# A change to a kernel

A Trainium2 kernel in raw Bass. Each change is traced through the code before it is run; then its result is given, and at the end why.

## The inputs

From the reference program:

~~~python
D_MODEL = 2048
BATCH = 1
SEQ = 128
DEPTH = 2
DEC_BATCH = 1
DEC_SEQ = 128
PAST_LEN = 128
GRID_W = 64
N_MIXERS = 2
NA_HEADS = 16
NA_HEAD_DIM = D_MODEL // NA_HEADS
WIN_ROWS_MAX = 8
WIN_COLS = 16
Q_COL_BLOCK = 16
K_COL_BAND = Q_COL_BLOCK + WIN_COLS
CTX_Q_BLOCK = 128
SSM_D_INNER = 2 * D_MODEL
SSM_HEAD_DIM = 64
SSM_HEADS = SSM_D_INNER // SSM_HEAD_DIM
SSM_GROUPS = 8
SSM_STATE = 128
SSM_CONV = 3
SSM_CHUNK = 128
SSM_CONV_DIM = SSM_D_INNER + 2 * SSM_GROUPS * SSM_STATE
SSM_IN_DIM = SSM_D_INNER + SSM_CONV_DIM + 2 * SSM_HEADS
D_FF = 4 * D_MODEL
NORM_EPS = 1e-6
NEG_INF = -1e30
kernel_name = "hybrid_na_ssd_prefix_dit_step"
_drawn_inputs = setup_inputs
def setup_inputs(seed: int = 0) -> dict:
    key = jax.random.key(seed)
    ks = iter(jax.random.split(key, 40))
    f32 = jnp.float32
    n_attn = (DEPTH + 1) // 2
    n_ssm = DEPTH // 2
    nrm = lambda shape, s: jax.random.normal(next(ks), shape, f32) * s
    gain = lambda shape: 1.0 + nrm(shape, 0.02)
    dt0 = jnp.exp(jax.random.uniform(next(ks), (n_ssm, 2, SSM_HEADS), f32, math.log(1e-3), math.log(1e-1)))
    return {
        "x_prompt": nrm((BATCH, SEQ, D_MODEL), 1.0),
        "x_sample": nrm((DEC_BATCH, DEC_SEQ, D_MODEL), 1.0),
        "cache_attn_k": nrm((DEC_BATCH, n_attn, PAST_LEN, NA_HEADS, NA_HEAD_DIM), 1.0),
        "cache_attn_v": nrm((DEC_BATCH, n_attn, PAST_LEN, NA_HEADS, NA_HEAD_DIM), 1.0),
        "state_ssm": nrm((DEC_BATCH, n_ssm, 2, SSM_HEADS, SSM_HEAD_DIM, SSM_STATE), 0.3),
        "c": nrm((DEC_BATCH, D_MODEL), 1.0),
        "c_ctx": nrm((D_MODEL,), 1.0),
        "mod_w": nrm((DEPTH, D_MODEL, 6 * D_MODEL), 0.5 * D_MODEL ** -0.5),
        "mod_b": nrm((DEPTH, 6 * D_MODEL), 0.02),
        "norm_mix": gain((DEPTH, D_MODEL)),
        "norm_mlp": gain((DEPTH, D_MODEL)),
        "mlp_w1": nrm((DEPTH, D_MODEL, D_FF), D_MODEL ** -0.5),
        "mlp_w2": nrm((DEPTH, D_FF, D_MODEL), D_FF ** -0.5),
        "na_wqkv": nrm((n_attn, D_MODEL, 3 * D_MODEL), D_MODEL ** -0.5),
        "na_wo": nrm((n_attn, D_MODEL, D_MODEL), D_MODEL ** -0.5),
        "na_rpb": nrm((n_attn, NA_HEADS, 2 * WIN_ROWS_MAX - 1, 2 * WIN_COLS - 1), 0.1),
        "ssm_w_in": nrm((n_ssm, D_MODEL, SSM_IN_DIM), D_MODEL ** -0.5),
        "ssm_conv_w": nrm((n_ssm, SSM_CONV, SSM_CONV_DIM), SSM_CONV ** -0.5),
        "ssm_conv_b": nrm((n_ssm, SSM_CONV_DIM), 0.02),
        "ssm_dt_bias": dt0 + jnp.log(-jnp.expm1(-dt0)),
        "ssm_a_log": jnp.log(jax.random.uniform(next(ks), (n_ssm, 2, SSM_HEADS), f32, 1.0, 16.0)),
        "ssm_d": 1.0 + nrm((n_ssm, 2, SSM_HEADS), 0.1),
        "ssm_norm": gain((n_ssm, SSM_D_INNER)),
        "ssm_w_out": nrm((n_ssm, SSM_D_INNER, D_MODEL), SSM_D_INNER ** -0.5),
        "final_norm": gain((D_MODEL,)),
    }
def setup_inputs(seed=0):
    import zlib
    import numpy as np
    out = dict(_drawn_inputs(seed))
    spreads = {}
    factors = {'norm_mlp': 4.452, 'na_rpb': 8.0, 'ssm_d': 4.258, 'ssm_norm': 8.0, 'final_norm': 2.85}
    for name, (base, spread) in spreads.items():
        noise = np.random.default_rng([zlib.crc32(name.encode()), seed]).standard_normal(out[name].shape)
        drawn = base * np.exp(spread * noise) if base else spread * noise
        out[name] = __import__('jax').numpy.asarray(drawn.astype(out[name].dtype))
    for name, factor in factors.items():
        out[name] = (out[name] * factor).astype(out[name].dtype)
    return out
~~~

## The kernel

This version passes the check below. Parts that the changes do not touch are left out, as marked.

~~~python
from contextlib import ExitStack
import numpy as np
import concourse.bass as bass
from concourse import mybir
F32 = mybir.dt.float32
F32R = mybir.dt.float32r
ALU = mybir.AluOpType
ACT = mybir.ActivationFunctionType
AX = mybir.AxisListType
P = 128
D = 2048
KT = D // P
SEQ = 128
TOK = 2 * SEQ
HEADS = 16
GRID_W = 64
WIN_ROWS_MAX = 8
WIN_COLS = 16
DFF = 4 * D
D_INNER = 2 * D
SSM_HEADS = 64
SSM_GROUPS = 8
XT_TILES = D_INNER // P
XBC_TILES = XT_TILES + 2 * SSM_GROUPS
NORM_EPS = 1e-6
NEG = -1e30
CH_KT = 4
CH_N = 512
HALF = CH_KT // 2 * CH_N
# ... lines 30 to 41 stand in the diff
        chunks.append((typ, k))
        k += typ == "L"
    return chunks
MIX = [("B", 0), ("dt", 0), ("C", 0), ("x", 0), ("x", 1), ("x", 2), ("B", 1), ("x", 3), ("C", 1), ("x", 4), ("z", 0),
       ("x", 5), ("z", 1), ("x", 6), ("z", 2), ("x", 7), ("z", 3), ("z", 4), ("z", 5), ("z", 6), ("z", 7)]
SCAN0 = 5
DT0 = 2
HALVES = 2 * SSM_GROUPS
CONVS = [m for m in MIX if m[0] not in ("z", "dt")]
AFTER_NORM = ("up0_0", "mix", "up1_0")
INTO_NORM = ("wo", "down0_3", "wout", "down1_3")
def mix_tile(kind, i):
    return 4 * i + {"x": 0, "z": 0, "B": XT_TILES, "C": XT_TILES + SSM_GROUPS, "dt": XBC_TILES}[kind]
def mix_col(kind, i):
    return (0 if kind == "z" else D_INNER) + mix_tile(kind, i) * P
class Phase:
    def __init__(self, name, kind, groups, w=None, k0=0, c0=0, operand=None, width=CH_N, **more):
        self.name, self.kind, self.groups, self.n = name, kind, groups, len(groups)
        self.w, self.k0, self.c0, self.operand, self.width = w, k0, c0, operand, width
        self.more = more
        self.has_l = any(t == "L" for t, _ in groups[0])
    def col0(self, rep):
        return mix_col(*MIX[rep]) if self.kind == "mix" else (rep % 8 if self.kind == "q" else rep) * self.width
    def wid(self, rep):
        return P if self.kind == "mix" and MIX[rep][0] == "dt" else self.width
    def l_at(self, rep):
        return [c for c, (t, _) in enumerate(self.groups[rep]) if t == "L"]
def layout(ins):
    (mod_w, w1, w2, wqkv, wo, w_in, w_out) = (ins[k] for k in (
        "mod_w", "mlp_w1", "mlp_w2", "na_wqkv", "na_wo", "ssm_w_in", "ssm_w_out"))
    ph = [Phase("mod", "mod", [pat("MMMM")] * 2)]
# ... lines 73 to 94 stand in the diff
        p.T0, p.G0, p.t0 = t, g, []
        for chunks in p.groups:
            p.t0.append(t)
            t += len(chunks)
        g += p.n if p.has_l else 0
    return ph
def chunk_source(ins, p, rep, typ, q, m):
    if typ == "M":
        layer, g = MODS[m // 4]
        view = ins["mod_w"][layer].rearrange("(t p) n -> p t n", p=P)
        return view[:, 4 * (m % 4):4 * (m % 4) + 4, bass.ds(g * CH_N, CH_N)]
    view = p.w.rearrange("(t p) n -> p t n", p=P)
    return view[:, p.k0 + 4 * q:p.k0 + 4 * q + 4, bass.ds(p.c0 + p.col0(rep), p.wid(rep))]
def program(nc, ins, outs):
    ph = layout(ins)
    by_name = {p.name: p for p in ph}
    where = [(p, r, c) for p in ph for r in range(p.n) for c in range(len(p.groups[r]))]
    typ_of = [p.groups[r][c][0] for p, r, c in where]
    N_CHUNKS = len(where)
    nth = [typ_of[:T].count(typ_of[T]) for T in range(N_CHUNKS)]
    l_chunks = [T for T in range(N_CHUNKS) if typ_of[T] == "L"]
    assert typ_of.count("M") == 4 * len(MODS)
    def l_done(T):
        return 4 * sum(t == "L" for t in typ_of[:T])
    def by_block(p, rep, c):
        ls = p.l_at(rep)
        first = c == ls[0] and len(ls) == len(p.groups[rep]) and (rep or p.name not in AFTER_NORM)
# ... lines 122 to 133 stand in the diff
        p, rep, c = where[T]
        j = p.l_at(rep).index(c)
        if p.name in AFTER_NORM and rep == 0 and j < 2:
            at = 2 + j
        else:
            at, turn = turn, 1 - turn
        place_of.append(at)
        last_in.append(seen.get(at))
        seen[at] = T
    def in_gap(p, rep):
        return rep == 0 and p.name in AFTER_NORM
    def rows_behind(p, rep, j):
        done = [c for c, (t, _) in enumerate(p.groups[rep]) if t == "M" and nth[p.t0[rep] + c] % 4 == 3]
        if in_gap(p, rep):
            return rows_done(p, rep) if j == 0 else []
        return [nth[p.t0[rep] + c] // 4 for c in done if sum(t == "L" for t, _ in p.groups[rep][:c]) == j]
    def rows_done(p, rep):
        return [nth[p.t0[rep] + c] // 4 for c, (t, _) in enumerate(p.groups[rep])
                if t == "M" and nth[p.t0[rep] + c] % 4 == 3]
    ctx = ExitStack()
    with ctx:
# ... lines 155 to 157 left out
        def sb(name, shape, dt=F32, offset=None):
            at = place[0] if offset is None else offset
            size = 4
            for s in shape[1:]:
                size *= s
            if offset is None:
                place[0] = at + (size + 31) // 32 * 32
                assert place[0] <= nc.sbuf_usable_end - 32, (name, place[0])
            return nc.alloc_sbuf_tensor_at(name, shape, dt, offset=at)
# ... lines 167 to 174 left out
        HL = sb("HL", [P, KT, 2 * TOK], F32R)
        at_HID = place[0]
        HID = sb("HID", [P, KT, 2 * TOK], F32R)
        at_R = place[0]
        ROOM = sb("ROOM", [P, XBC_TILES, TOK])
        U = sb("U", [P, 4, TOK])
        PAR = sb("PAR", [P, 5, P])
# ... lines 182 to 184 left out
        modv = sb("modv", [P, 2, MOD_BLOCKS, 2])
        cond_w = sb("cond_w", [P, KT * 2 + 30])
        cond = cond_w[:, 0:KT * 2].rearrange("p (t v) -> p t v", v=2)
# ... lines 188 to 195 left out
        one = sb("one", [P, 1])
# ... lines 197 to 202 left out
        x_tok = sb("x_tok", [P, 2, D], offset=at_R)
        SQ = sb("SQ", [P, KT, TOK], offset=at_R + 16384)
        SQ0 = sb("SQ0", [P, KT, TOK], offset=at_HID)
        rows = sb("rows", [P, 5, P], offset=at_R + 32768)
        d_all = sb("d_all", [P, 2, SSM_HEADS], offset=at_ea)
        win = sb("win", [P, 2, P], offset=at_ea + 1024)
        csil = sb("csil", [P, 2, KT], offset=at_R + 40960)
        biasm = sb("biasm", [P, HEADS, P], offset=at_HID + 24576)
        qT = sb("qT", [P, KT, TOK], offset=at_R)
        kT = sb("kT", [P, KT, TOK], offset=at_R + 16384)
        vT = sb("vT", [P, KT, TOK], offset=at_R + 32768)
        ck = sb("ck", [P, D], offset=at_HL)
        cv = sb("cv", [P, D], offset=at_HL + 8192)
        v_tok = sb("v_tok", [P, 2, D], offset=at_HL + 16384)
        k_tok = sb("k_tok", [P, D], offset=at_R + 32768)
        prob = sb("prob", [P, 2, 384], offset=at_R + 40960)
        probT = sb("probT", [P, 2, 384], offset=at_R + 40960 + 3072)
        ckT = sb("ckT", [P, 3, P], offset=at_R + 40960 + 6144)
        smax = sb("smax", [P, 2, 2], offset=at_R + 40960 + 7680)
        ssum = sb("ssum", [P, 2, 2], offset=at_R + 40960 + 7712)
        dts = sb("dts", [P, 13, TOK], offset=at_HID + 16384)
        bc = [sb("bc_prompt", [P, 2, 8, P], offset=at_HID), sb("bc_sample", [P, 2, 8, P], offset=at_HID + 8192)]
        s_in = sb("s_in", [P, 4, 2 * P], offset=at_HID + 16384)
        h0T = sb("h0T", [P, 2, 512], offset=at_HID + 20480)
        xd = sb("xd", [P, 2, 512], offset=at_HID + 24576)
        xe = sb("xe", [P, 2, 512], offset=at_HID + 28672)
        cbm = sb("cbm", [P, 2, P])
        ea = sb("ea", [P, 2, 4, P], offset=at_ea)
# ... lines 231 to 243 stand in the diff
        raw_in = [sem(f"raw_in{i}") for i in range(RAW_SLOTS)]
        hi_ready = sem("hi_ready")
        lo_ready = sem("lo_ready")
        w_read = sem("w_read")
        m_read = sem("m_read")
        evac = sem("evac")
        bank_free = sem("bank_free")
        group_out = sem("group_out")
        e2_step = sem("e2_step")
        silu_out = sem("silu_out")
        m_rows_in = sem("m_rows_in")
        m_cols = sem("m_cols")
        mod_out = sem("mod_out")
        d_in, d_step, d_cols = [sem(f"d_in{j}") for j in range(2)], sem("d_step"), sem("d_cols")
# ... lines 258 to 263 left out
        act_step, dve_step = sem("act_step"), sem("dve_step")
# ... lines 265 to 269 left out
        oper_hi, oper = sem("oper_hi"), sem("oper")
# ... lines 271 to 277 left out
        pt_t, pt_in, o_ready = sem("pt_t"), sem("pt_in"), sem("o_ready")
# ... lines 279 to 290 left out
        ysq, ysq_pe, y_root, y_hi, y_op = (sem(n) for n in ("ysq", "ysq_pe", "y_root", "y_hi", "y_op"))
# ... lines 292 to 297 left out
        mix, wout = by_name["mix"], by_name["wout"]
# ... lines 299 to 304 left out
        def l_T(p, rep, j):
            return p.t0[rep] + p.l_at(rep)[j]
        def norm_next(p, rep):
            return p.name in INTO_NORM and rep == p.n - 1
        def split_ahead(k, rep):
            p = ph[k]
            if rep + 1 < p.n:
                return l_T(p, rep + 1, 0) if p.has_l else None
            return l_T(ph[k + 1], 0, 0) if k + 1 < len(ph) else None
# ... lines 314 to 317 left out
        def _(sp):
            ac_v = ac_dram.rearrange("(d h) t -> d h t", d=2)
            def load_units(h):
                if h == 0:
                    sp.wait_ge(ac_w, 16)
                g, r = h // 2, h % 2
                for d in range(2):
                    if h >= 2:
                        sp.wait_ge(unit_pe, 2 * (h - 2) + d + 1)
                    sp.dma_start(bc[r][:, d, :, :], ac_v[d:d + 1, 8 * g:8 * g + 8, r * SEQ:(r + 1) * SEQ]
                                   .to_broadcast([P, 8, SEQ])).then_inc(bc_in[r][d], 16)
            def load_ea(g):
                if g:
                    sp.wait_ge(y_sb, 2 * g)
                for d in range(2):
                    for e in range(2):
# ... lines 334 to 342 stand in the diff
                if T >= RAW_SLOTS:
                    if typ_of[T - RAW_SLOTS] == "L":
                        sp.wait_ge(lo_ready, 2 * (nth[T - RAW_SLOTS] + 1))
                    else:
                        sp.wait_ge(m_read, nth[T - RAW_SLOTS] + 1)
                n = p.wid(rep) if typ == "L" else CH_N
# ... lines 349 to 363 stand in the diff
                        load_ea(h // 2)
                    if c == 1:
                        load_units(h)
            def store_y(r, cols):
                sp.dma_start(outs[("y_prompt", "y_sample")[r]][0, :, cols], y_tok[:, r, cols]).then_inc(f_done, 16)
            sp.wait_ge(y_v, 1)
            store_y(0, slice(0, D // 2))
            sp.wait_ge(y_a, 1)
            store_y(1, slice(0, D // 2))
            for part in range(2):
                sp.wait_ge(y_v, part + 2)
                sp.wait_ge(y_a, part + 2)
                for r in range(2):
                    store_y(r, slice(D // 2 + part * D // 4, D // 2 + (part + 1) * D // 4))
            sp.wait_ge(f_done, 96)
        @block.gpsimd
        def _(pool):
# ... lines 381 to 393 left out
            pool.wait_ge(w_read, l_done(by_name["q"].t0[26]))
            pool.dma_start(tri[:, :, :], c[:, 1:3, :]).then_inc(gin, 16)
            pool.dma_start(win[:, :, :], c[:, 3:5, :]).then_inc(gin, 16)
            pool.dma_start(d_all[:, :, :], ins["ssm_d"][0:1].to_broadcast([P, 2, SSM_HEADS])).then_inc(gin, 16)
# ... lines 398 to 400 left out
            NC, NR = 2 * WIN_COLS - 1, 2 * WIN_ROWS_MAX - 1
            for rq in range(2):
                for rk in range(2):
                    src = bass.AP(rpb.tensor, (rk - rq + WIN_ROWS_MAX - 1) * NC + WIN_COLS - 1 - (GRID_W - 1),
                                  [[1, GRID_W], [NR * NC, HEADS], [1, GRID_W]])
                    pool.dma_start(biasm[rq * GRID_W:(rq + 1) * GRID_W, :, rk * GRID_W:(rk + 1) * GRID_W],
                                   src).then_inc(bin_, 16)
            pool.wait_ge(w_read, l_done(by_name["wo"].T0))
# ... lines 409 to 429 left out
            def add_squares(rep, g):
                pool.wait_ge(ysq, g + 1)
                nc.gpsimd.tensor_tensor(U[:, 0:2, :], U[:, 0:2, :], U[:, 2:4, :], ALU.add).then_inc(ssq_step, 1)
                pool.wait_ge(ssq_step, max(2 * g, 1))
                if g == 0:
                    nc.gpsimd.tensor_tensor(ssq[:, :], U[:, 0, :], U[:, 1, :], ALU.add).then_inc(ssq_sum, 1)
                    return
                nc.gpsimd.tensor_tensor(U[:, 0, :], U[:, 0, :], U[:, 1, :], ALU.add).then_inc(ssq_step, 1)
                pool.wait_ge(ssq_step, 2 * g + 1)
                pool.wait_ge(ssq_sum, g)
                nc.gpsimd.tensor_tensor(ssq[:, :], ssq[:, :], U[:, 0, :], ALU.add).then_inc(ssq_sum, 1)
# ... lines 441 to 451 left out
            pool.wait_ge(st_done[0], 16 * SSM_GROUPS)
            pool.wait_ge(st_done[1], 16 * SSM_GROUPS)
        @block.scalar
        def _(act):
            asteps = [0]
            def link(i):
                asteps[0] += 1
                i.then_inc(act_step, 1)
                act.wait_ge(act_step, asteps[0])
# ... lines 461 to 474 left out
            def square(b, p):
# ... lines 476 to 481 left out
                if p.name == "down1_3":
                    nc.scalar.activation(XG[:, 12 + b, :], X[:, 12 + b, :], ACT.Copy,
                                         scale=PAR[:, 4, 12 + b:13 + b]).then_inc(xg_a, 1)
# ... lines 485 to 489 left out
            def phase(k, beside=None):
                p = ph[k]
                for rep in range(p.n):
# ... lines 493 to 518 left out
                    gi, width = p.G0 + rep, p.wid(rep)
                    for b in range(width // P):
                        act.wait_ge(w_read, 4 * nth[l_T(p, rep, -1)] + (b + 1 if width == CH_N else 4))
# ... lines 522 to 534 left out
            def copy_rows(mg):
# ... lines 536 to 538 left out
                if mg == len(MODS) - 1:
                    act.wait_ge(st_done[0], 16 * SSM_GROUPS)
                nc.scalar.activation(m_rows[:, :], MROW[mg % 2][:, :], ACT.Copy).then_inc(m_rows_in, 1)
            def squares_before(p, rep):
                before = rep - 1 if p.kind == "mix" else len(MIX) - 1 if p.name == "wout" and rep == 0 else -1
                return MIX[before][1] if before >= 0 and MIX[before][0] == "z" else None
            norms = [0]
            def norm(layer, shift, p):
# ... lines 547 to 549 left out
                nc.scalar.activation(r_tok, STAT[:, 0:2], ACT.Sqrt, scale=1.0 / D, bias=col[:, 3:4]).then_inc(rms_root, 1)
                for t in range(4):
                    if t >= early(p):
                        split(l_T(p, 0, t))
                    for u in range(2):
                        act.wait_ge(xr_ready, 5 + 5 * k + (u + 1 if t == 0 else t + 2))
                        tiles = slice(4 * t + 2 * u, 4 * t + 2 * u + 2)
                        for j in range(4 * t + 2 * u, 4 * t + 2 * u + 2):
                            for r in range(2):
                                c = slice(r * SEQ, (r + 1) * SEQ)
                                to = HL[:, j, c] if t == 0 else SQ[:, j, c]
                                i = nc.scalar.activation(to, SQ[:, j, c], ACT.Identity, scale=modA[:, j, r:r + 1],
                                                         bias=modv[:, layer, shift + j, r:r + 1])
# ... lines 563 to 568 left out
            def first_operand(k):
                act.wait_ge(mod_ready, k + 1)
                if k == 0:
                    for u in range(2):
                        act.wait_ge(xr_ready, u + 1)
                        for j in range(2 * u, 2 * u + 2):
                            for r in range(2):
                                c = slice(r * SEQ, (r + 1) * SEQ)
                                i = nc.scalar.activation(HL[:, j, c], SQ0[:, j, c], ACT.Identity, scale=modA[:, j, r:r + 1],
                                                         bias=modv[:, 0, j, r:r + 1])
# ... lines 579 to 581 left out
                for j in range(4 * k, 4 * k + 4):
                    for r in range(2):
                        c = slice(r * SEQ, (r + 1) * SEQ)
                        i = nc.scalar.activation(SQ0[:, j, c], SQ0[:, j, c], ACT.Identity, scale=modA[:, j, r:r + 1],
                                                 bias=modv[:, 0, j, r:r + 1])
                link(i)
                nc.scalar.activation(HL[:, 4 * k:4 * k + 4, 0:TOK], SQ0[:, 4 * k:4 * k + 4, :], ACT.Copy).then_inc(oper_hi, 1)
# ... lines 589 to 605 left out
            nc.scalar.activation(r_tok, rbc[:, 2:4], ACT.Sqrt, scale=1.0 / D, bias=col[:, 3:4]).then_inc(rms_root, 1)
# ... lines 607 to 611 left out
            for rep in range(32):
# ... lines 613 to 619 left out
                for b in range(4):
                    act.wait_ge(w_read, 4 * nth[l_T(q_phase, rep, 0)] + b + 1)
# ... lines 622 to 638 left out
            def a_exp(h):
# ... lines 640 to 642 left out
                nc.scalar.activation(prob[:, h % 2, 0:128], bank[h % 2][:, 0:128], ACT.Exp,
                                     bias=smax[:, h % 2, 0:1], accum_out=ssum[:, h % 2, 0:1])
                nc.scalar.activation(prob[:, h % 2, 128:384], bank[h % 2][:, 128:384], ACT.Exp,
                                     bias=smax[:, h % 2, 1:2], accum_out=ssum[:, h % 2, 1:2]).then_inc(ex_ready, 1)
# ... lines 647 to 688 left out
            def segments(h, d):
                g, r = h // 2, h % 2
                act.wait_ge(bc_in[r][d], 16 * (g + 1))
                for e in range(8):
                    hd = d * SSM_HEADS + 8 * g + e
                    i = nc.scalar.activation(bc[r][:, d, e, :], bc[r][:, d, e, :], ACT.Relu, scale=-1.0,
                                             bias=ac_tok[:, r, hd:hd + 1])
# ... lines 696 to 713 left out
            def y_high(g):
# ... lines 715 to 717 left out
                else:
                    act.wait_ge(unit_pe, 2 * HALVES)
                    act.wait_ge(yo_pe, 2 * SSM_GROUPS)
                act.wait_ge(group_out, mix.G0 + MIX.index(("z", g)) + 1)
# ... lines 722 to 761 left out
            def beside_wout(rep, c):
# ... lines 763 to 768 left out
                if c == 6:
                    act.wait_ge(ysq_pe, 1)
                    nc.scalar.activation(rbc[:, :], STAT[:, 0:TOK], ACT.Sqrt, scale=1.0 / D_INNER,
                                         bias=col[:, 3:4]).then_inc(y_root, 1)
            phase(12, beside=beside)
            phase(13, beside=beside_wout)
            norm(1, 3 * KT, ph[14])
# ... lines 776 to 778 left out
            nc.scalar.activation(r_tok, STAT[:, 0:2], ACT.Sqrt, scale=1.0 / D, bias=col[:, 3:4]).then_inc(rms_root, 1)
            act.wait_ge(xr_ready, 21)
            nc.scalar.activation(y_tok[:, 1, 0:D // 2], y_tok[:, 1, 0:D // 2], ACT.Copy,
# ... lines 782 to 788 left out
                i.then_inc(y_a, 1)
        @block.vector
        def _(dve):
            dsteps = [0]
            e2 = [0]
            def link(i):
                dsteps[0] += 1
                i.then_inc(dve_step, 1)
                dve.wait_ge(dve_step, dsteps[0])
            def split(T):
                k = nth[T]
                for u in range(2):
# ... lines 801 to 809 stand in the diff
                dve.wait_ge(hi_ready, 2 * k + u + 1)
                s = slice(u * n, (u + 1) * n)
# ... lines 812 to 836 stand in the diff
                steps = E2_STEPS.get(p.kind, 0)
                e2_0 = e2[0]
                e2[0] += steps * p.n
                def finish(rep):
                    gi = p.G0 + rep
                    dve.wait_ge(bank_free, 4 * (gi + 2))
                    tiles = slice(4 * rep, 4 * rep + 4)
                    Uall = U[:, :, :]
                    def step(i, s):
                        i.then_inc(e2_step, 1)
                        dve.wait_ge(e2_step, e2_0 + steps * rep + s)
                    if p.kind == "q":
                        g = rep % 8
                        to = (qT if g < 4 else kT)[:, 4 * (g % 4):4 * (g % 4) + 4, :]
                        scale = float(P) ** -0.5 if g < 4 else 1.0
                        if rep < 8:
                            i = nc.vector.tensor_scalar(to, Uall, scale, None, ALU.mult)
                        else:
                            i = nc.vector.scalar_tensor_tensor(to, Uall, scale, to, ALU.mult, ALU.add)
                    elif p.kind == "v":
                        i = nc.vector.tensor_copy(vT[:, tiles, :], Uall)
                    elif p.kind == "w1":
                        step(nc.vector.scalar_tensor_tensor(Uall, Uall, 0.0, Uall, ALU.max, ALU.mult), 1)
                        step(nc.vector.tensor_copy(HID[:, tiles, 0:TOK], Uall), 2)
                        i = nc.vector.tensor_tensor(HID[:, tiles, TOK:2 * TOK], Uall, HID[:, tiles, 0:TOK],
                                                    ALU.subtract)
                    elif p.kind == "res":
# ... lines 864 to 869 left out
                def residual(rep, b):
                    layer, gate = p.more["layer"], p.more["gate"]
# ... lines 872 to 881 left out
                def sum_squares(rep):
                    dve.wait_ge(sq_ready, 7 * INTO_NORM.index(p.name) + rep)
                    i = nc.vector.tensor_tensor(SQ[:, 0:4, :], SQ[:, 0:4, :], SQ[:, 4 * rep - 4:4 * rep, :], ALU.add)
                    link(i)
                    if rep == 3:
                        nc.vector.tensor_tensor(SQ[:, 0:2, :], SQ[:, 0:2, :], SQ[:, 2:4, :], ALU.add).then_inc(sq_sum, 1)
                def times_gain(t):
                    tiles = slice(4 * t, 4 * t + 4)
                    g4 = PAR[:, 4, tiles].unsqueeze(2).to_broadcast([P, 4, TOK])
                    nc.vector.tensor_tensor(XG[:, tiles, :], X[:, tiles, :], g4, ALU.mult).then_inc(xg_v, 1)
                for rep in range(p.n):
# ... lines 893 to 919 left out
                    gi, width = p.G0 + rep, p.wid(rep)
                    for b in range(width // P):
                        dve.wait_ge(evac, 4 * gi + (b + 1 if width == CH_N else 4))
                        if width < CH_N:
                            nc.vector.scalar_tensor_tensor(dts[:, 0, :], bank[0][:, 0:TOK], col[:, 0:1], dts[:, 1, :],
                                                           ALU.add, ALU.add).then_inc(bank_free, 4)
                            continue
                        nc.vector.tensor_tensor(U[:, b, :], bank[b][:, 0:TOK], U[:, b, :], ALU.add).then_inc(bank_free, 1)
# ... lines 928 to 939 left out
            def mod_bias(mg):
                dve.wait_ge(m_cols, mg + 1)
                layer, g = MODS[mg]
                bias = PAR[:, layer, 4 * g:4 * g + 4].unsqueeze(2).to_broadcast([P, 4, 2])
# ... lines 944 to 946 left out
                nc.vector.tensor_tensor(out, out, bias, ALU.add).then_inc(mod_out, 1)
            norms = [0]
            def scales(p):
                if p.name == "down1_3":
                    return
                layer, scale, gain = {"wo": (0, 4 * KT, PAR[:, 2, 96:112]), "down0_3": (1, KT, PAR[:, 1, 112:128]),
                                      "wout": (1, 4 * KT, PAR[:, 2, 112:128])}[p.name]
                if (layer, scale // 4 + 3) in MODS:
                    dve.wait_ge(mod_out, 2 + MODS.index((layer, scale // 4 + 3)))
# ... lines 956 to 958 left out
            def times_root(SQ, j, n):
                rn = RALL.unsqueeze(1).to_broadcast([P, n, TOK])
                nc.vector.tensor_tensor(SQ[:, j:j + n, :], X[:, j:j + n, :], rn, ALU.mult).then_inc(xr_ready, 1)
# ... lines 962 to 969 left out
            def norm(layer, shift, p):
# ... lines 971 to 977 left out
                def value(u):
                    first_value(SQ, layer, shift, u, 5 + 5 * k)
                def low(t, u):
# ... lines 981 to 983 left out
                    nc.vector.tensor_tensor(HL[:, tiles, TOK:2 * TOK], v, HL[:, tiles, 0:TOK],
                                            ALU.subtract).then_inc(oper, 1)
# ... lines 986 to 1008 left out
            nc.vector.memset(one[:, :], 1.0).then_inc(init, 1)
            dve.wait_ge(par_t, 1)
            nc.vector.tensor_copy(PAR[:, 0, :], bank[0][:, 0:P]).then_inc(par_in, 1)
# ... lines 1012 to 1018 left out
            nc.vector.tensor_copy(PAR[:, 1:4, :], bank[0][:, P:].rearrange("p (s c) -> p s c", s=3)).then_inc(par_in, 1)
            dve.wait_ge(par_t, 3)
            nc.vector.tensor_copy(PAR[:, 4, 0:16], bank[1][:, 0:16]).then_inc(par_in, 1)
            def scale_ready(k):
                dve.wait_ge(mod_out, 2 + MODS.index((0, 4 + k)))
                g = PAR[:, 1, 96 + 4 * k:100 + 4 * k].unsqueeze(2).to_broadcast([P, 4, 2])
                nc.vector.scalar_tensor_tensor(modA[:, 4 * k:4 * k + 4, :], modv[:, 0, KT + 4 * k:KT + 4 * k + 4, :], 1.0, g,
                                               ALU.add, ALU.mult).then_inc(mod_ready, 1)
            def first_low(k):
                dve.wait_ge(oper_hi, k + 2)
                s = slice(4 * k, 4 * k + 4)
                nc.vector.tensor_tensor(HL[:, s, TOK:2 * TOK], SQ0[:, s, :], HL[:, s, 0:TOK], ALU.subtract).then_inc(oper, 1)
# ... lines 1031 to 1038 left out
            for u in range(2):
# ... lines 1040 to 1044 left out
                nc.vector.tensor_tensor(HL[:, tiles, TOK:2 * TOK], U[:, tiles, :], HL[:, tiles, 0:TOK],
                                        ALU.subtract).then_inc(oper, 1)
# ... lines 1047 to 1078 left out
            def d_norm(h):
# ... lines 1080 to 1082 left out
                nc.vector.tensor_scalar(prob[:, h % 2, 128:384], prob[:, h % 2, 128:384], ssum[:, h % 2, 1:2], None,
                                        ALU.mult).then_inc(pr_ready, 1)
            def d_out(h):
                dve.wait_ge(o_ready, h + 1)
                link(nc.vector.tensor_copy(HID[:, h, 0:TOK], bank[4 + h % 2][:, 0:TOK]))
                nc.vector.tensor_tensor(HID[:, h, TOK:2 * TOK], bank[4 + h % 2][:, 0:TOK], HID[:, h, 0:TOK],
                                        ALU.subtract).then_inc(oper, 1)
# ... lines 1090 to 1101 left out
            def dt_part(rep, c):
                R = lambda j: dts[:, j, :]
                if (rep, c) == (0, 0):
                    dve.wait_ge(dt_a, 1)
                    nc.vector.tensor_scalar(R(3), R(2), 1.0, None, ALU.add).then_inc(dt_v, 1)
# ... lines 1107 to 1111 left out
                elif (rep, c) == (0, 2):
# ... lines 1113 to 1115 left out
                    nc.vector.tensor_scalar(R(8), R(7), col[:, 2:3], -1.0, ALU.mult, ALU.mult).then_inc(dt_v, 1)
# ... lines 1117 to 1121 left out
                elif (rep, c) == (2, 3):
                    dve.wait_ge(dt_a, 4)
                    nc.vector.tensor_tensor(w_end[:, :], dts[:, 12, 0:P], dt_tok[:, 0, :], ALU.mult).then_inc(dt_v, 1)
                    dve.wait_ge(dt_v, 4)
                    dve.wait_ge(ac_w, 16)
            def conv(rep):
                kind, m = MIX[rep]
                gi, t0, n = mix.G0 + rep, mix_tile(kind, m), conv_index(kind, m)
# ... lines 1130 to 1150 left out
            def gate(g):
# ... lines 1152 to 1154 left out
                nc.vector.tensor_tensor(ROOM[:, s, :], ROOM[:, s, :], U[:, :, :], ALU.mult).then_inc(group_out, 1)
            def scan_front(h):
# ... lines 1157 to 1161 left out
                nc.vector.tensor_tensor(cbm[:, :, :], cb2, tri[:, :, :], ALU.mult).then_inc(cb_ready, 1)
# ... lines 1163 to 1177 left out
            def decayed(h):
                dve.wait_ge(cb_ready, h + 1)
                for d in range(2):
                    dve.wait_ge(dec_ready, 2 * h + d + 1)
                    m = cbm[:, d:d + 1, :].to_broadcast([P, 8, P])
                    nc.vector.tensor_tensor(bc[h % 2][:, d, :, :], bc[h % 2][:, d, :, :], m, ALU.mult).then_inc(mm_ready, 1)
# ... lines 1184 to 1204 left out
            def y_low(g):
# ... lines 1206 to 1211 left out
                i.then_inc(y_op, 1)
# ... lines 1213 to 1249 left out
            nc.vector.tensor_scalar(y_tok[:, 0, 0:D // 2], y_tok[:, 0, 0:D // 2], r_tok[:, 0:1], None,
                                    ALU.mult).then_inc(y_v, 1)
            for j in (4, 6):
                dve.wait_ge(f_t, j + 1)
                for r in range(2):
                    i = nc.vector.tensor_scalar(y_tok[:, r, 2 * j * P:(2 * j + 2) * P].rearrange("p (t d) -> p t d", t=2),
                                                last_bank(j).rearrange("p (t g d) -> p t g d", t=2, g=2)[:, :, r, :],
                                                r_tok[:, r:r + 1], None, ALU.mult)
                i.then_inc(y_v, 1)
        @block.tensor
        def _(pe):
            def phase(k, ready, beside=None):
                p = ph[k]
                A = {"HL": (HL, HL), "HID": (HID, HID), "YY": (HL, HID), None: None}[p.operand]
                for s in range(p.n):
                    ls = p.l_at(s)
                    nb = p.wid(s) // P
                    chunks = list(enumerate(p.groups[s]))
                    for c, (typ, q) in chunks[1:] + chunks[:1] if p.kind == "q" else chunks:
                        T = p.t0[s] + c
                        if typ == "M":
# ... lines 1271 to 1279 stand in the diff
                        halves = s == 0 and (p.name in AFTER_NORM and not block_order or p.kind == "q")
                        if not halves:
                            sem_, value = ready(q)
                            pe.wait_ge(sem_, value)
                        def products(b, kts):
                            for kt in kts:
                                hi = HI[at][:, kt * n + b * P:kt * n + (b + 1) * P]
                                lo = LO[at][:, kt * n + b * P:kt * n + (b + 1) * P]
                                first, last = c == ls[0] and kt == 0, c == ls[-1] and kt == 3
                                a = A[q // 4][:, 4 * (q % 4) + kt, :]
                                if kt % 2:
                                    nc.tensor.matmul(bank[b][:, 0:TOK], lo, a[:, 0:TOK], start=False, stop=False)
                                i = nc.tensor.matmul(bank[b][:, :], hi, a, start=first, stop=last)
                                if kt % 2 == 0:
# ... lines 1294 to 1298 left out
                        if block_order:
                            for b in range(nb):
                                bank_wait(b)
                                if b == 0:
                                    for u in range(2):
                                        pe.wait_ge(lo_ready, 2 * nth[T] + u + 1)
                                        if halves:
                                            sem_, value = ready(q, u)
                                            pe.wait_ge(sem_, value)
# ... lines 1308 to 1314 left out
                                        mean_square(norms[0], 0)
                                        mean_square(norms[0], 1)
                        else:
                            for u in range(2):
                                pe.wait_ge(lo_ready, 2 * nth[T] + u + 1)
                                if halves:
                                    sem_, value = ready(q, u)
                                    pe.wait_ge(sem_, value)
                                for b in range(nb):
                                    if u == 0:
                                        bank_wait(b)
                                    i = products(b, (2 * u, 2 * u + 1))
# ... lines 1327 to 1337 stand in the diff
            read = [0]
            def strips(T):
                m, mg = nth[T], nth[T] // 4
                pe.wait_ge(raw_in[T % RAW_SLOTS], 16 * (T // RAW_SLOTS + 1))
                if m % 4 == 0 and mg >= 2:
                    pe.wait_ge(m_rows_in, mg - 1)
                for kt in range(CH_KT):
                    at = 2 * (4 * (m % 4) + kt)
                    i = nc.tensor.matmul(MROW[mg % 2][32 * kt:32 * kt + 32, :], cond_w[:, at:at + 32],
                                         raw[:, T % RAW_SLOTS, kt * CH_N:(kt + 1) * CH_N],
                                         start=m % 4 == 0, stop=m % 4 == 3)
                i.then_inc(m_read, 1)
                if m % 4 == 1:
                    combine()
                read[0] = m + 1
            def combine():
# ... lines 1354 to 1359 left out
                for b in range(4):
                    i = nc.tensor.transpose(MCOL[:, b * P:(b + 1) * P], m_rows[:, b * P:(b + 1) * P], ident[:, :])
                i.then_inc(m_cols, 1)
            norms = [0]
            ones = one[:, 0:1].to_broadcast([P, P])
# ... lines 1365 to 1498 left out
            def p_out(h):
                pe.wait_ge(pt_in, h + 1)
                if h >= 2:
                    pe.wait_ge(oper, 5 + h - 1)
# ... lines 1503 to 1507 left out
            pe.wait_ge(mod_out, rows_done(by_name["v"], 3)[0] + 2)
# ... lines 1509 to 1621 left out
            def beside_wout(rep, c):
                if rep == 0 and c == 5:
                    pe.wait_ge(ssq_sum, SSM_GROUPS)
                    pe.wait_ge(y_sb, HALVES)
                    nc.tensor.matmul(STAT[:, 0:TOK], ones, ssq[:, :], start=True, stop=True).then_inc(ysq_pe, 1)
# ... lines 1627 to 1651 left out
def kernel(**inputs):
# ... lines 1653 to 1659 left out
    ins = {name[3:]: nc.dram_tensor(name, a.shape, _mybir.dt.from_np(a.dtype), kind="ExternalInput").ap()
# ... lines 1661 to 1666 left out
~~~

## The check

Each version is built for the chip and then run in the instruction-level simulator with its race detector on. The run must end, and the outputs must be finite and agree with the reference within bounds. A version can fail by a data race, a semaphore race, a deadlock, NaN or inf, wrong values, a read of memory that it has not written, or a refusal by the build. The simulator fills memory that was never written with NaN and refuses most reads of bytes that still belong to an earlier tile. The race detector takes semaphore waits and drains, with what follows from them, as order. Queue order serves between TensorE's matmuls and transposes, except in the row-tile case below; on another engine it does not order a compute instruction's write after an earlier compute instruction's read, whatever the distance. It also counts as data races, when nothing orders them, two engines on one PSUM bank and 32-partition quadrant, reads included; two matmuls from different row tiles of one tiling mode into one bank and quadrant; and two Pool instructions in which different Q7 cores both read or both write the same 16 partitions, the cores being counted from each operand's start partition. A wait on an engine's compute instruction covers its earlier compute instructions. Most reads of SBUF or PSUM bytes last written under another tensor's name are refused, padding included.

## Change 1, to the kernel above

~~~diff
--- before.py
+++ after.py
@@ -30,12 +30,21 @@
 RAW_SLOTS = 4
 MOD_BLOCKS = 6 * KT
 N_QUARTERS = DFF // D
-MODS = ([(0, 0), (0, 4)] + [(0, g) for k in range(3) for g in (k + 1, 5 + k, 8 + k)] + [(0, g) for g in range(11, 24)]
-        + [(1, g) for g in range(14)] + [(1, 23)])
-MODS_D = [(1, g) for g in range(14, 23)]
-PIECES = 16 * len(MODS_D)
-def piece_at(i):
-    return min(PIECES, 4 * max(i, 0) // 3)
+MODS = ([(0, 0), (0, 4)] + [(0, g) for k in range(3) for g in (k + 1, 5 + k, 8 + k)] + [(0, 11)]
+        + [(0, g) for g in range(14, 24)] + [(1, g) for g in (0, 1, 2, 3, 4, 5, 6, 7, 18, 22, 20, 21)])
+PANEL = 32
+class OwnSums:
+    def __init__(self, panels, width, first, rate, before):
+        self.panels, self.width, self.first, self.rate = panels, width, first, rate
+        self.kts = CH_KT // width
+        self.per_chunk = 2 * self.kts
+        self.pieces, self.chunks = PANEL * len(panels), KT // self.kts * len(panels)
+        self.p0, self.d0, self.s0 = before
+    def after(self):
+        return self.p0 + self.pieces, self.d0 + self.chunks, self.s0 + len(self.panels)
+    def behind(self, i):
+        at = [self.p0 + min(self.pieces, max(j - self.first, 0) * self.rate[0] // self.rate[1]) for j in (i, i + 1)]
+        return range(*at)
 def pat(s, k=0):
     chunks = []
     for typ in s:
@@ -73,22 +82,22 @@
     quarters = [pat("L" + m, k) for k in range(4) for m in (("MM",) * 4 + ("M",) * 4 if k < 3 else ("M",) * 4 + ("",) * 4)]
     ph.append(Phase("q", "q", quarters, w=wqkv[0], c0=0, operand="HL"))
     mixed, plain = pat("MLMLMLML"), pat("LLLL")
-    ph.append(Phase("v", "v", [mixed] * 4, w=wqkv[0], c0=2 * D, operand="HL"))
-    ph.append(Phase("wo", "res", [mixed] * 4, w=wo[0], operand="HID", layer=0, gate=2 * KT))
-    fewer = [pat("MLMLMLL"), pat("MLLMLL")] * 2
-    fewest = [pat("MLLMLL")] * 2 + [pat("MLLLL")] * 2
+    three, two, single = pat("MLMLMLL"), pat("MLLMLL"), pat("MLLLL")
+    ph.append(Phase("v", "v", [three] * 4, w=wqkv[0], c0=2 * D, operand="HL"))
+    ph.append(Phase("wo", "res", [three] * 4, w=wo[0], operand="HID", layer=0, gate=2 * KT))
+    seven, six = [two, two, two, single], [two, single] * 2
     gap_first = {"up0_0": pat("LMMLMMLL"), "mix": pat("LLMMMMLL"), "up1_0": pat("LLMMMMLL")}
+    first_mlp = {"up0_0": [gap_first["up0_0"]] + [mixed] * 3, "down0_0": seven, "up0_1": seven, "down0_1": seven,
+                 "up0_2": seven, "down0_2": six, "up0_3": six, "down0_3": [plain] * 4}
     for layer in range(2):
         if layer == 1:
             ph.append(Phase("mix", "mix", [gap_first["mix"]] + [plain] * (len(MIX) - 1), w=w_in[0], c0=0, operand="HL"))
             ph.append(Phase("wout", "res", [pat("L" * 8)] * 4, w=w_out[0], operand="YY", layer=1, gate=2 * KT))
         for quarter in range(N_QUARTERS):
-            if quarter == 0:
-                groups = [gap_first[f"up{layer}_0"]] + (fewer[:3] if layer == 0 else [plain] * 3)
-            else:
-                groups = [plain] * 4 if layer else fewer if quarter < 3 else fewest
-            ph.append(Phase(f"up{layer}_{quarter}", "w1", groups, w=w1[layer], c0=quarter * D, operand="HL"))
-            ph.append(Phase(f"down{layer}_{quarter}", "res", fewer if layer == 0 and quarter < 3 else [plain] * 4,
+            up, down = f"up{layer}_{quarter}", f"down{layer}_{quarter}"
+            second = [gap_first["up1_0"] if quarter == 0 else plain] + [plain] * 3
+            ph.append(Phase(up, "w1", second if layer else first_mlp[up], w=w1[layer], c0=quarter * D, operand="HL"))
+            ph.append(Phase(down, "res", [plain] * 4 if layer else first_mlp[down],
                             w=w2[layer], k0=quarter * KT, operand="HID", layer=layer, gate=5 * KT))
     t = g = 0
     for p in ph:
@@ -122,12 +131,22 @@
         return c == ls[-1] or first or p.wid(rep) < CH_N
     def read_count(T, u):
         return 4 * nth[T] + 4 if by_block(*where[T]) else 4 * nth[T] + 2 * (u + 1)
-    DL = nth[by_name["up0_0"].t0[1] + by_name["up0_0"].l_at(1)[0]]
-    D0 = DL + 3
+    def l_number(name, chunks):
+        p = by_name[name]
+        return nth[p.t0[0] + p.l_at(0)[0]] + chunks
+    own = []
+    for panels, width, first, rate in (
+            ([(0, 12)], 2, l_number("v", -3), (2, 1)),
+            ([(1, g) for g in range(8, 18, 2)], 2, l_number("up0_0", 7), (3, 2)),
+            ([(1, 19)], 1, l_number("wout", 9), (5, 2)),
+            ([(1, 23)], 1, l_number("up1_0", 7), (3, 2))):
+        own.append(OwnSums(panels, width, first, rate, own[-1].after() if own else (0, 0, 0)))
+    panels = [(o, j) for o in own for j in range(len(o.panels))]
     def pieces_behind(i):
-        return range(piece_at(i - D0), piece_at(i - D0 + 1)) if i >= D0 else range(0)
-    def l_of_piece(k):
-        return next(i for i in range(D0, len(l_chunks)) if k in pieces_behind(i))
+        return [n for o in own for n in o.behind(i)]
+    def l_of_piece(n):
+        return next(i for i in range(len(l_chunks)) if n in pieces_behind(i))
+    last_piece_at = [l_of_piece(PANEL * s + PANEL - 1) for s in range(len(panels))]
     place_of, last_in, turn = [], [], 0
     seen = {}
     for T in l_chunks:
@@ -231,13 +250,17 @@
         s_out = [m_rows[:, :].rearrange("p (b n) -> p b n", b=4), sb("s_out1", [P, 4, P])[:, :, :]]
         b_tok = flip
         ssq = rbc
-        raw_d = sb("raw_d", [P, 2, CH_KT * CH_N], offset=at_R + 16384)
-        acc = sb("acc", [P, 2, 2, CH_N], offset=at_R + 40960)
+        raw_d, acc = [], []
+        for o, at_raw, at_acc in ((own[0], at_HID, at_HID + 16384), (own[1], at_R + 16384, at_R + 32768),
+                                  (own[2], at_R, at_R + 32768), (own[3], at_R + 16384, at_R + 32768)):
+            n = o.width * CH_N
+            raw_d.append(sb(f"raw_d{len(raw_d)}", [P, 2, o.kts, n], offset=at_raw))
+            acc.append(sb(f"acc{len(acc)}", [P, min(2, len(o.panels)), 2, n], offset=at_acc))
         y_tok = sb("y_tok", [P, 2, D], offset=at_R)
         XG = sb("XG", [P, KT, TOK], offset=at_R + 32768)
         r_tok = rbc[:, 0:2]
         bank = [ctx.enter_context(nc.psum_tensor(f"bank{i}", [P, 512], F32)) for i in range(8)]
-        DCOL = bank[5][:, 0:8]
+        DCOL = bank[5][:, 0:16]
         STAT, MCOL, MROW = bank[5], bank[6], (bank[7], bank[4])
         RALL = bank[5][:, TOK:2 * TOK]
         ac_dram = nc.dram_tensor("ac_scratch", (P, TOK), F32, kind="Internal").ap()
@@ -334,9 +357,11 @@
                         src = ac_v[d:d + 1, 8 * g + e:8 * g + 8:2, SEQ:].to_broadcast([64, 4, SEQ])
                         sp.dma_start(ea[64 * e:64 * e + 64, d, :, :], src).then_inc(ea_in, 16)
             d_loads = {}
-            for d in range(4 * len(MODS_D)):
-                at = DL + 1 if d < 2 else l_of_piece(4 * (d - 2) + 3) + 3
-                d_loads.setdefault(at, []).append(d)
+            for o in own:
+                for j in range(o.chunks):
+                    at = o.first - 2 if j < 2 else l_of_piece(o.p0 + o.per_chunk * (j - 1) - 1) + 3
+                    d_loads.setdefault(at, []).append((o, j))
+            d_room = [(oper, 5), (oper, 29), (y_op, SSM_GROUPS), (oper, 45)]
             for T in range(N_CHUNKS):
                 p, rep, c = where[T]
                 typ, q = p.groups[rep][c]
@@ -349,15 +374,18 @@
                 dst = raw[:, T % RAW_SLOTS, 0:CH_KT * n].rearrange("p (t n) -> p t n", t=CH_KT)
                 sp.dma_start(dst, chunk_source(ins, p, rep, typ, q, nth[T])).then_inc(raw_in[T % RAW_SLOTS], 16)
                 if typ == "L" and nth[T] in d_loads:
-                    for d in d_loads[nth[T]]:
-                        if d < 2:
-                            sp.wait_ge(oper, 29)
+                    for o, j in d_loads[nth[T]]:
+                        i, d = own.index(o), o.d0 + j
+                        if j < 2:
+                            room, value = d_room[i]
+                            sp.wait_ge(room, value)
                         else:
-                            sp.wait_ge(d_step, 4 * (d - 1))
-                        layer, g = MODS_D[d // 4]
+                            sp.wait_ge(d_step, o.p0 + o.per_chunk * (j - 1))
+                        layer, g = o.panels[j // (KT // o.kts)]
+                        kt = o.kts * j % KT
                         view = ins["mod_w"][layer].rearrange("(t p) n -> p t n", p=P)
-                        src = view[:, 4 * (d % 4):4 * (d % 4) + 4, bass.ds(g * CH_N, CH_N)]
-                        sp.dma_start(raw_d[:, d % 2, :].rearrange("p (t n) -> p t n", t=CH_KT), src).then_inc(d_in[d % 2], 16)
+                        src = view[:, kt:kt + o.kts, bass.ds(g * CH_N, o.width * CH_N)]
+                        sp.dma_start(raw_d[i][:, j % 2, :, :], src).then_inc(d_in[d % 2], 16)
                 h = rep - SCAN0
                 if p.kind == "mix" and h >= 0:
                     if c == 0 and h % 2:
@@ -801,9 +829,9 @@
                     low_half(T, u)
                 for d in pieces_behind(k):
                     sum_piece(d)
-                for gd in range(len(MODS_D)):
-                    if k == l_of_piece(16 * gd + 15) + 4:
-                        own_bias(gd)
+                for m in range(len(panels)):
+                    if k == last_piece_at[m] + 4:
+                        own_bias(m)
             def low_half(T, u):
                 p, rep, c = where[T]
                 n, k = CH_KT // 2 * p.wid(rep), nth[T]
@@ -812,25 +840,26 @@
                 nc.vector.tensor_tensor(LO[place_of[k]][:, s], raw[:, T % RAW_SLOTS, s], HI[place_of[k]][:, s],
                                         ALU.subtract).then_inc(lo_ready, 1)
             def sum_piece(n):
-                d, kt = n // 4, n % 4
-                gd, t = d // 4, 4 * (d % 4) + kt
+                o, j = panels[n // PANEL]
+                i, kt, v = own.index(o), n % PANEL // 2, n % 2
+                c = (n - o.p0) // o.per_chunk
+                d = o.d0 + c
+                if n % o.per_chunk == 0:
+                    dve.wait_ge(d_in[d % 2], 16 * (d // 2 + 1))
+                w, to = raw_d[i][:, c % 2, kt % o.kts, :], acc[i][:, j % 2, v, :]
                 if kt == 0:
-                    dve.wait_ge(d_in[d % 2], 16 * (d // 2 + 1))
-                if n:
-                    dve.wait_ge(d_step, n)
-                for v in range(2):
-                    w, to = raw_d[:, d % 2, kt * CH_N:(kt + 1) * CH_N], acc[:, gd % 2, v, :]
-                    if t == 0:
-                        i = nc.vector.tensor_scalar(to, w, cond[:, t, v:v + 1], None, ALU.mult)
-                    else:
-                        i = nc.vector.scalar_tensor_tensor(to, w, cond[:, t, v:v + 1], to, ALU.mult, ALU.add)
-                i.then_inc(d_step, 1)
-            def own_bias(gd):
-                dve.wait_ge(d_cols, gd + 1)
-                layer, g = MODS_D[gd]
-                bias = PAR[:, layer, 4 * g:4 * g + 4].unsqueeze(2).to_broadcast([P, 4, 2])
-                link(nc.vector.tensor_tensor(modv[:, layer, 4 * g:4 * g + 4, :], DCOL.rearrange("p (b v) -> p b v", b=4),
-                                             bias, ALU.add))
+                    nc.vector.tensor_scalar(to, w, cond[:, kt, v:v + 1], None, ALU.mult).then_inc(d_step, 1)
+                else:
+                    dve.wait_ge(d_step, n - 1)
+                    nc.vector.scalar_tensor_tensor(to, w, cond[:, kt, v:v + 1], to, ALU.mult, ALU.add).then_inc(d_step, 1)
+            def own_bias(m):
+                dve.wait_ge(d_cols, m + 1)
+                o, j = panels[m]
+                layer, g = o.panels[j]
+                blocks = 4 * o.width
+                bias = PAR[:, layer, 4 * g:4 * g + blocks].unsqueeze(2).to_broadcast([P, blocks, 2])
+                link(nc.vector.tensor_tensor(modv[:, layer, 4 * g:4 * g + blocks, :],
+                                             DCOL[:, 0:2 * blocks].rearrange("p (b v) -> p b v", v=2), bias, ALU.add))
             E2_STEPS = {"w1": 2}
             def phase(k, beside=None):
                 p = ph[k]
@@ -1271,9 +1300,9 @@
                             if not in_gap(p, s):
                                 strips(T)
                             continue
-                        for gd in range(len(MODS_D)):
-                            if nth[T] == l_of_piece(16 * gd + 15) + 2:
-                                own_columns(gd)
+                        for m in range(len(panels)):
+                            if nth[T] == last_piece_at[m] + 2:
+                                own_columns(m)
                         at = place_of[nth[T]]
                         n = p.wid(s)
                         block_order = by_block(p, s, c)
@@ -1327,11 +1356,13 @@
                                 i.then_inc(w_read, 2)
                         if beside:
                             beside(s, q)
-            def own_columns(gd):
-                pe.wait_ge(d_step, 16 * (gd + 1))
-                for b in range(4):
+            def own_columns(m):
+                pe.wait_ge(d_step, PANEL * (m + 1))
+                o, j = panels[m]
+                for b in range(4 * o.width):
                     for v in range(2):
-                        i = nc.tensor.matmul(DCOL[:, 2 * b + v:2 * b + v + 1], acc[:, gd % 2, v, b * P:(b + 1) * P], one[:, 0:1],
+                        i = nc.tensor.matmul(DCOL[:, 2 * b + v:2 * b + v + 1],
+                                             acc[own.index(o)][:, j % 2, v, b * P:(b + 1) * P], one[:, 0:1],
                                              start=b == 0 and v == 0, stop=True, skip_group_check=True)
                 i.then_inc(d_cols, 1)
             combined = [0]
~~~

### Trace

1. The hunks in order.
- Constants: `MODS` shrinks; `OwnSums` replaces `MODS_D` and `piece_at`.
- `layout`: fewer M chunks in v, wo and the first MLP.
- `program`: four `own` runs, `panels`, `last_piece_at`.
- Buffers: `raw_d` and `acc` become lists over HID and ROOM; `DCOL` grows to 16 columns of bank 5.
- SP: `d_loads`, `d_room`, `d_in`.
- DVE: `sum_piece` and `own_bias`, on `d_step` and `d_cols`.
- PE: `own_columns`.

2. Do the counts satisfy `assert typ_of.count("M") == 4 * len(MODS)`? `MODS` holds 2+9+1+10+12 = 34 entries, so 136 chunks. M chunks: mod 8, q 40, v 12, wo 12, up0_0 4+12, four `seven` phases 28, two `six` phases 12, mix 4, up1_0 4. The sum is 136. Missing from `MODS` are (0,12), (0,13), (1,8) to (1,17), (1,19) and (1,23), exactly the panels.

3. Are MODS rows ready when used? By the end of wo, 72 M chunks give groups 0 to 17; index 17 is (0,19), the last scale of layer 0's MLP. By the end of up0_0, 88 chunks give 22 groups, through (0,23). By down0_3, 128 give 32, through (1,22). (1,20) comes in mix's gap, (1,21) in up1_0's. Each precedes its gate.

4. Space. `own[0]`: raw 2·2·1024·4 = 16384 at HID, acc 8192 to HID+24576, where `biasm` starts. `own[1]`: raw R+16384 to 32768, acc 16384 to R+49152, exactly ROOM's end. `own[2]`: raw R to R+16384, acc 4096. `own[3]` also fits inside ROOM.

5. Piece order. Piece n reads what piece n-2 wrote; `dve.wait_ge(d_step, n - 1)` proves n-2 complete. Pieces 0 and 1 of a panel write fresh sums; reuse of an acc slot follows an `own_bias` that waited for `d_cols`. The closing line is `dve.wait_ge(d_cols, m + 1)`.

6. DMA slots. Run sizes are 8, 40, 4 and 4 chunks, so every `d0` (0, 8, 48, 52) is even and slot j%2 agrees with `d_in[d % 2]`. Chunk 2 of `own[0]` waits for `d_step` 4, the four pieces of chunk 0. Chunk 7 waits for 24. It is issued behind load first+14, and its pieces follow split first+14, whose raw data was issued before it. No cycle appears there. Each increment of 16 on one semaphore is consumed before the next is issued.

7. `own[0]` against SQ0 and HID. `(oper, 5)` is `first_low(3)`, after `oper_hi` 5, hence after the ACT work on SQ0. Pieces run behind Lv-3 to Lv+12, columns at Lv+14, bias at Lv+16, wo's first chunk, which `split_ahead` places in v. `d_out` then writes HID after a wait on PE's reading of acc.

8. `own[1]`: 160 pieces at 3/2 end behind up0_0+113; columns at +115, bias at +117. SQ is rewritten by squares that follow DVE's residual of down0_3 rep 0, after +115's products. DVE's raw reads are earlier. Closed.

9. `own[2]`: load behind wout+7, waiting `y_op` 8; pieces +9 to +21, bias +25. ROOM tiles 0-15 and 32-35 are dead once all eight `y_low` have run. Whether `y_low(7)` precedes split +8 in DVE's order is in left-out lines; PE needs it at q=7 anyway. Scales of (1,16..19) skip the `mod_out` wait, but `link` in `own_bias` covers (1,18).

10. `own[3]`: `(oper, 45)` = 5+16+8·3. Pieces +7 to +28, bias at split +32, up1_1's first chunk. Gate 23 is used by down1_0 rep 3 (+28 to +31). The split ahead must precede that residual; its place is in left-out lines, though splitting ahead of the group's evacuation is what the name says.

11. `own_columns` with width 2 writes 16 columns with `start` only at the first. The PSUM page of the Trainium skill says the first clears the bank's bits and later ones overwrite clear columns. Legal.

12. What else moved? `MROW[mg % 2]` is bank 7 for even groups and bank 4 for odd. Before, v ended at group 15 (64 chunks) and wo began at group 16, bank 7. Now v ends at group 14 (60 chunks), and wo's first chunk is m = 60, mg = 15, bank 4. Attention uses `bank[4 + h % 2]` for its output, so bank 4 holds head 14.

13. Is PE's write of bank 4 ordered after the reads of head 14? `d_out(14)` reads `bank[4]` twice on DVE and raises `oper` to 20. `p_out(15)` waits `pe.wait_ge(oper, 5 + h - 1)` = 19, which covers only `d_out(13)`, bank 5. wo's pattern is `MLMLMLL`, so `strips(T)` comes before any `ready(q)` wait. Its own waits are `raw_in`, whose load depends on slots freed long before, and `pe.wait_ge(m_rows_in, mg - 1)` = 14, ACT's copy of group 13, also before attention.

14. Could another wait close it? `pe.wait_ge(pt_in, h + 1)` = 16 would, only if its increment were ordered after `d_out(14)`; the separate `oper` wait in `p_out` for h-2 suggests `pt_in` does not carry such order. The remaining lines after `p_out` are left out. In the old order the first wo strip went to bank 7, so this path needed no guard against `d_out(14)`, and the diff adds none. The PSUM page of the Trainium skill counts a TensorE write with a VectorE read on one bank and quadrant as a collision.

15. Other parity moves: mix's gap now uses bank 7 and up1_0's gap bank 4; the latter comes well after scan readers. The mix gap's copy is consumed by a combine in left-out lines.

16. Weighing: counts, space, slots and piece order close. The open fault met first is wo's first row strip into bank 4 beside `d_out(14)`'s reads, with no printed wait between them. The late bias of (1,23) and the `y_op` wait rank behind. The forecast is a data race, with doubt left by the unseen attention lines.

Verdict before the run: it fails with a data race (chance of passing: 40 in 100).

### Result

The version failed with a data race.

~~~text
PsumBankConflict: PSUM bank conflict (core 0): PE WRITE(bank4) and the earlier DVE READ(bank4) both use PSUM bank 4, partitions 0-31, and nothing orders them: the earlier instruction is DVE instruction #491 and engine PE is only synchronized with DVE instructions through #490.
Prior Instruction I-7472 : DVE TensorCopy wait:S[o_ready]>=15 out=[dt.float32r@HID_54_set+7168:[[8192, 128], [1, 256]]] in=[dt.float32@bank4_set:[[512, 128], [1, 256]]]  update:S[dve_step]++1
Current Instruction I-14361 :  PE Matmult wait:S[m_rows_in]>=14 out=[dt.float32@bank4_set:[[512, 32], [1, 512]]] in=[dt.float32@raw_49_set:[[8192, 128], [1, 512]], dt.float32@cond_w_62_set:[[62, 128], [1, 32]]] start_tensor_calc=True stop_tensor_calc=False tile_size=(128, 32) tile_position=(0, 0) 
~~~

## Trying a fix

Step 13 found it: Matmult I-14361, with `m_rows_in` >= 14, is the strip of m = 60, mg = 15. I-7472, DVE #491, is `d_out(14)`'s first read of bank 4. A repair must hold that strip until `oper` is 20, raised by `d_out(14)`'s second read.

~~~diff
--- before.py
+++ after.py
@@ -1370,4 +1370,6 @@
             def strips(T):
                 m, mg = nth[T], nth[T] // 4
+                if T == by_name["wo"].T0:
+                    pe.wait_ge(oper, 5 + HEADS - 1)
                 pe.wait_ge(raw_in[T % RAW_SLOTS], 16 * (T // RAW_SLOTS + 1))
                 if m % 4 == 0 and mg >= 2:
~~~

At wo's first chunk PE waits for `oper` 5 + 16 - 1 = 20, which covers both reads of bank 4 by `d_out(14)`. That work needs only `o_ready` 15, raised by earlier PE work, so a deadlock is unlikely. Later strips follow in PE order. No space or count moves. The risk is a second fault hidden so far: mix's gap now on bank 7, up1_0's on bank 4, or the late bias of (1,23). Chance of passing: 66 in 100.

The patched version passed the check.

The pass confirms that `oper` 20 orders the strip after both reads by `d_out(14)`; the patched version was not run on a chip. It is a cure and undoes nothing of the change. The sentence "A repair must hold that strip until `oper` is 20" is too strict: any other wait that covers the second read would do, and so would a bank whose last accesses by other engines are already ordered before the strip. It gives up any overlap of wo's first strip with `d_out(14)`. "That work needs only `o_ready` 15" holds for `d_out`'s printed wait; what DVE runs before it is in left-out lines, so that part was a guess, though the run ended.

## Why change 1 failed

The rule is the one that step 14 cites: a TensorE write that overlaps a VectorE read in one bank and quadrant raises `PSUM_COLLISION` and spoils data, so the write needs a wait that covers the read. Before the change, 64 M chunks preceded wo; its first strip had mg = 16 and went to bank 7, away from head 14. A chip is exposed too whenever the two overlap; not run.

The trace in hindsight. The forecast was right. Steps 12 to 14 decided it, and they hold.

Step 14 rested on a guess that `pt_in` and the left-out lines after `p_out` carry no order past `d_out(14)`; the message settles that. The late bias of (1,23) and the `y_op` wait, ranked behind in step 16, stand unchanged in the patched version, so its pass settles both for the checker. The same holds for the parity moves of step 15: mix's gap on bank 7 and up1_0's gap on bank 4 pass as they are.

To carry over. When a change alters how many chunks come before a phase, recompute the parity of every alternating PSUM bank at the phase boundary, and check that the first write is ordered after the other engines' last accesses to the bank it now gets.
